# A change to a kernel

A Trainium2 kernel in raw Bass. Each change is traced through the code before it is run; then its result is given, and at the end why.

## The inputs

From the reference program:

~~~python
D_MODEL = 1024
BATCH = 1
SEQ = 512
DEPTH = 1
ROPE_THETA = 10000.0
NORM_EPS = 1e-6
Q_BLOCK = 128
DIFF_HEADS = 4
DIFF_HEAD_DIM = 64
DIFF_V_DIM = 2 * DIFF_HEAD_DIM
DIFF_WIDTH = DIFF_HEADS * DIFF_V_DIM
DIFF_QK_COLS = DIFF_HEADS * 2 * DIFF_HEAD_DIM
MLA_HEADS = 4
MLA_NOPE = 128
MLA_ROPE = 64
MLA_V = 128
MLA_Q_RANK = 384
MLA_KV_RANK = 256
MLA_WIDTH = MLA_HEADS * MLA_V
SPLIT_SIZES = (DIFF_QK_COLS, DIFF_QK_COLS, DIFF_WIDTH, DIFF_WIDTH,
               MLA_Q_RANK, MLA_KV_RANK, MLA_ROPE, MLA_WIDTH,
               D_MODEL, D_MODEL)
IN_COLS = sum(SPLIT_SIZES)
GRID_W = 64
CTX_LEN = 256
N_MIXERS = 2
N_HY_LAYERS = (DEPTH + N_MIXERS - 1) // N_MIXERS
N_ML_LAYERS = DEPTH // N_MIXERS
EPS = 1e-6
SHORT_W = 3
HY_EMB_BANDS = 16
HY_EMB_DIM = 1 + 2 * HY_EMB_BANDS
HY_FILTER_WIDTH = 64
HY_MAX_DECAY = math.log(1e-2) / 0.3
HY_MIN_DECAY = math.log(1e-2) / 1.5
ML_INNER = 2 * D_MODEL
ML_HEADS = 4
ML_HEAD_DIM = ML_INNER // ML_HEADS
ML_QKV_BLOCK = 4
def setup_inputs(seed=0):
    out = dict(first_inputs(seed))
    for name, value in second_inputs(seed + 1).items():
        if name != "x":
            out[name + "_2"] = value
    return out
def setup_inputs(seed=0):
    import zlib
    import numpy as np
    out = dict(_drawn_inputs(seed))
    spreads = {}
    factors = {'diff_lambda_q1': 8.0,
     'diff_lambda_k1': 5.835,
     'diff_lambda_q2': 200.0,
     'diff_lambda_k2': 2.683,
     'diff_subln': 4.235,
     'mla_q_norm': 8.0,
     'mla_kv_norm': 8.0,
     'mod_b_2': 3.383,
     'norm_g_2': 8.0,
     'final_g_2': 19.799,
     'hy_b_in_2': 8.0,
     'hy_sc_b_2': 8.0,
     'hy_f_b1_2': 8.0,
     'hy_f_b2_2': 7.698,
     'hy_f_b3_2': 7.082,
     'hy_freq_2': 8.0,
     'hy_b_out_2': 200.0,
     'ffn_conv_b_2': 59.027}
    for name, (base, spread) in spreads.items():
        noise = np.random.default_rng([zlib.crc32(name.encode()), seed]).standard_normal(out[name].shape)
        drawn = base * np.exp(spread * noise) if base else spread * noise
        out[name] = jnp.asarray(drawn.astype(out[name].dtype))
    for name, factor in factors.items():
        out[name] = (out[name] * factor).astype(out[name].dtype)
    return out
~~~

## The kernel

This version passes the check below. Parts that the changes do not touch are left out, as marked.

~~~python
from contextlib import ExitStack
import math
import numpy as np
import concourse.bass as bass
from concourse import mybir
F32 = mybir.dt.float32
BF16 = mybir.dt.bfloat16
F32R = mybir.dt.float32r
I32 = mybir.dt.int32
ALU = mybir.AluOpType
ACT = mybir.ActivationFunctionType
AX = mybir.AxisListType
P = 128
SEQ, D = 512, 1024
TT = SEQ // P
KD = D // P
NORM_EPS = 1e-6
HEADS = 4
HALF = 32
UNITS = 2 * HEADS
# ... lines 21 to 27 left out
ROWS, COLS = SEQ // 64, 64
# ... lines 29 to 33 left out
NF = SEQ // RES
# ... lines 35 to 39 left out
SLOT = 4096
LINE = 128
# ... lines 42 to 54 stand in the diff
PI_3 = float(np.float32(TWO_PI - PI_1 - PI_2))
ROUNDER = 1.5 * 2.0 ** 23
# ... lines 57 to 59 left out
for _name, _n in (("ident", P), ("norm_in", KD), ("norm_g1", KD), ("norm_g2", KD), ("q_norm", KQ), ("kv_norm", KKV),
                  ("hy_b_in", 24), ("hy_sc_w", 72), ("hy_sc_b", 24), ("conv_w", 9 * KF), ("conv_b", KF),
                  ("mod_b", MOD_TILES), ("minus_t", TT), ("f_b", 3), ("freq", 1), ("subln", 1)):
# ... lines 63 to 67 left out
for _name, _n in (("pos_emb", SEQ), ("f_w1", FW), ("f_w2", FW), ("f_w3", 2 * FW)):
# ... lines 69 to 77 left out
(C_DQ, C_DK, C_DV, C_LAT0, C_LAT1, C_DGATE, C_UQ, C_UKV, C_MGATE, C_GD0, C_GD1, C_GM0, C_GM1,
# ... lines 79 to 85 left out
BY_TOKENS = (C_DQ, C_DK, C_DV, C_LAT0, C_LAT1, C_DGATE, C_MGATE, C_WO0, C_WO1, C_HYO, C_HYO + 1)
LAT_W = (Q_RANK + KV_RANK + 2 * HALF) // 2
PIECE = SLOT // 4
NET_AFTER = (2, 4, 7)
PIECES = 4
# ... lines 91 to 97 stand in the diff
        if name not in sems:
            sems[name] = ctx.enter_context(nc.semaphore(name))
        return sems[name]
    with ctx:
# ... lines 102 to 114 left out
        def part(ap):
            pitch, n = ap.ap[0]
            first, column = divmod(ap.offset, pitch)
            a, b, twin = next(x for x in twins[ap.tensor.name] if x[0] <= column < x[1])
            return bass.AP(twin, first * (b - a) + column - a, [[b - a, n]] + [list(x) for x in ap.ap[1:]])
        x_sb = sb_twice("x_sb", [P, TT, D])
        hT = sb_twice("hT", [P, KD, SEQ])
        ring = sb_twice("ring", [P, RING, SLOT])
        mod_g = sb("mod_g", [P, 2, D])
        row = sb_twice("row", [P, D])
# ... lines 125 to 127 left out
        stat = sb("stat", [P, 96])
# ... lines 129 to 131 left out
        modc = sb("modc", [P, MOD_TILES])
        arena = sb_twice("arena", [P, 111 * 256], [(256 * a, 256 * b) for a, b in ((0, 44), (54, 70), (70, 111))])
        bank = [ctx.enter_context(nc.psum_tensor(f"bank{i}", [P, 512], F32))[:, :] for i in range(8)]
        def at(kb, n, tiles=None):
            ap = arena[:, int(kb * 256):int(kb * 256) + n]
            return ap if tiles is None else ap.rearrange("p (a b) -> p a b", a=tiles)
# ... lines 138 to 152 left out
        cqT = at(91, KQ * SEQ, KQ)
        ckv_low = at(89, 4096, KKV)[:, :, 0:SEQ]
        ckvT = at(71, KKV * SEQ, KKV)
        roped = [at(75, 2048, TT), at(83, 2048, TT)]
        kr2 = at(83, TT * P, TT)
        qr = at(85, 1024, TT)
# ... lines 159 to 165 stand in the diff
        probs1 = [at(54, 1280), at(59, 1280)]
        probs2 = at(64, 1280)
# ... lines 168 to 170 left out
        sgd = at(91, KD * SEQ, KD)
        sgm = at(32, KD * SEQ, KD)
        junk = at(54, D)
        x_norm = at(16, TT * D, TT)
        norm_row = at(48, D)
        fout = at(0, 2 * D)
        wout = [at(8, D), at(24, D)]
        wout_high = [at(12, D), at(28, D)]
        abs_sum = [at(70, 512), at(52, 512)]
        deltas = at(58, D)
        bias_row = at(107, D)[0:1, :]
        norm_half = [at(79, 512)[0:1, :], row[0:1, SEQ:D]]
# ... lines 183 to 187 left out
        h3T = row[:, 0:SEQ]
        rope_tmp = row[:, SEQ:D]
        fwd_tab = at(75, 1024, 8)
        inv_tab = at(79, 1024, 8)
# ... lines 192 to 197 left out
        x0c = at(0, KD * SEQ, KD)
# ... lines 199 to 222 left out
        MHALF, ONE, NLAM, RNORM, SUBLN = 64, 68, 69, 78, 86
        def st(c, n=1, parts=P):
            return stat[0:parts, c:c + n]
        def chunk(c):
            return ring[:, slot_of(c), :]
        def chunk_landed(eng, c, more=0):
            i = sum(slot_of(b) == slot_of(c) for b in range(C_DK, c + 1))
            eng.wait_ge(sem(f"chunk_landed{slot_of(c)}"), 16 * i + more)
# ... lines 231 to 240 left out
        FIRST_GATE = len(pieces)
        pieces += [(C_GD0, j, "fill_done", j + 5) for j in range(4)]
        pieces += [((C_GD1, C_GM0, C_GM1)[j // 4], j % 4, "gate_done", j + 1) for j in range(12)]
        FIRST_PD = len(pieces)
# ... lines 245 to 313 left out
        cq_low = chunk(C_UQ)[:, KQ * UQ_W:KQ * UQ_W + KQ * SEQ].rearrange("p (k t) -> p k t", k=KQ)
# ... lines 315 to 322 left out
        def _(sp):
            for m in range(TT):
                sp.dma_start(x_sb[:, m, :], x_d[m * P:(m + 1) * P, :]).then_inc(sem(f"x_in{m}"), 16)
            def load_chunk(c):
                before = [b for b in range(c) if slot_of(b) == slot_of(c)]
                if before:
                    name, count = chunk_used[before[-1]]
                    sp.wait_ge(sem(name), count)
                n = {C_UQ: KQ * UQ_W, C_UKV: KKV * UKV_W}.get(c, SLOT)
# ... lines 332 to 338 stand in the diff
            for c in range(C_DK, C_HYO + 2):
                if c != C_FOUT:
                    load_chunk(c)
                if c == C_WO0:
                    sp.wait_ge(sem("merge_done"), KD)
                    sp.dma_start(fout, stream_d[C_FOUT][:, 0:2 * D]).then_inc(sem("fout_in"), 16)
            for m in range(TT):
                sp.dma_start(x_sb[:, m, :], spill_d[m * P:(m + 1) * P, :]).then_inc(sem(f"x_in{m}"), 16)
            load_chunk(C_UP)
            load_chunk(C_UP + 1)
            with nc.sync.Fori(0, 7, 2) as past:
                for t in range(2):
                    c = C_UP + 2 + t
                    sp.wait_ge(sem("up_done"), 4 * past + 4 * (t + 1))
                    sp.dma_start(chunk(c), stream_d[past + c]).then_inc(sem(f"chunk_landed{slot_of(c)}"), 16)
            for c in range(C_UP + 10, N_CHUNKS):
                load_chunk(c)
            for m in range(TT):
                sp.wait_ge(sem("y_ready"), m + 1)
                sp.dma_start(out_d[m * P:(m + 1) * P, 512:D], out_tok[m][:, 512:D]).then_inc(sem("y_stored"), 16)
            sp.wait_ge(sem("y_stored"), 32 * TT)
        @block.tensor
        def _(pe):
            held = {}
            def take(b, name, count):
                if b in held and held[b] != (name, count):
                    pe.wait_ge(sem(held[b][0]), held[b][1])
                held[b] = (name, count)
# ... lines 367 to 580 left out
            def fill(u, qs=range(PIECES), last=True):
# ... lines 582 to 600 left out
                else:
                    pe.wait_ge(sem("piece_low"), FIRST_GATE + u - 4 + 1)
# ... lines 603 to 606 left out
            def values(u, between=None):
# ... lines 608 to 614 left out
                def weigh(i):
# ... lines 616 to 619 left out
                    product(bank[7][:, i * P:(i + 1) * P],
                            [(pT[i % 2][:, j * P:(j + 1) * P], v[:, j, h * P:(h + 1) * P])
                             for j in range(i + 1)]).then_inc(sem("pv_done"), 1)
# ... lines 623 to 634 left out
            def turn_output(u):
                pe.wait_ge(sem("o_ready"), u + 1)
# ... lines 637 to 689 left out
            for i in range(2 * KD):
                o = ((qT, kT), (qn, dv))[i // KD]
                d = i % KD
                if d == 0:
                    pe.wait_ge(sem("oT_low"), (HEADS, UNITS)[i // KD])
                if i % 2 == 0:
                    pe.wait_ge(sem("piece_low"), FIRST_PD + i // 2 + 1)
# ... lines 697 to 701 left out
            def abs_norm(n):
# ... lines 703 to 705 left out
                nc.tensor.matmul(bank[b][0:1, :], st(ONE), abs_sum[n], start=True, stop=True).then_inc(sem("norm_done"), 1)
# ... lines 707 to 777 left out
            def taps_spectrum(c):
# ... lines 779 to 784 left out
                take(1, "spec_copied", 2 * i + 1)
                transform(1, [table(2)], even, odd)
                take(0, "spec_read", i + 1)
                transform(0, [table(0)], even, odd)
                take(2, "spec_copied", 2 * i + 2)
                transform(2, [table(1), table(3)], even, odd)
                take(3, "spec_read", i + 1)
                transform(3, [table(1), minus_3], odd, even)
            def z_spectrum(c):
                pe.wait_ge(sem("zT_out"), 2 * c + 2)
                z = lambda res: zT[:, res, c * CH:(c + 1) * CH]
                for b, res in ((1, 2), (0, 0), (3, 3), (2, 1)):
                    take(b, "spec_read", Z_SPEC[c] + 1)
                    transform(b, [table(res)], z, z)
            def turn_normed(tag, src, k, banks):
# ... lines 800 to 804 left out
                take(b, f"{tag}_high", k + 1)
                turn(b, [src[:, m, k * P:(k + 1) * P] for m in range(TT)]).then_inc(sem(f"{tag}_turned"), 1)
            pe.wait_ge(sem("tables_in"), 32)
            taps_spectrum(0)
            def second_spectrum():
                pe.wait_ge(sem("n2_full"), KD)
                taps_spectrum(1)
# ... lines 812 to 826 stand in the diff
            first_tiles(FIRST_HYZ, x_low, 4, "hyz_done", "n2", lambda i: ("hyz_conv", i + 1),
# ... lines 828 to 832 left out
            def turn_z(c):
                pe.wait_ge(sem("z_ready"), c + 1)
                take(7, "zT_out", c + 1)
                z = z_buf[c % 2].rearrange("p (m r) -> p r m", r=RES)
                turn(7, [z[:, res, :] for res in range(RES)]).then_inc(sem("z_turned"), 1)
            def inverse(i):
                c, cs = i // 2, slice(i % 2 * P, (i % 2 + 1) * P)
                if i == 0:
                    pe.wait_ge(sem("tables_in"), 48)
                pe.wait_ge(sem("spec_read"), Z_SPEC[c] + 1)
                b = inverse_bank(i)
                take(b, "y_out", i + 1)
                for res in range(RES):
                    ins = product(bank[b][:, res * NF:(res + 1) * NF],
                                  [(uv_block(c, P_BLOCK[res])[:, cs], inv_tab[:, res, :]),
                                   (uv_block(c, Q_BLOCK[res])[:, cs], inv_tab[:, RES + res, :])])
# ... lines 849 to 855 stand in the diff
            for c in (1, 2):
# ... lines 857 to 914 left out
            first = PIECES + 8
# ... lines 916 to 931 left out
        def _(act):
            def wait(name, count):
                act.wait_ge(sem(name), count)
            def copy(out, in_):
                return nc.scalar.activation(out, in_, ACT.Copy)
            def split_high(p, past=0):
                if p < PIECES:
                    wait(f"first_landed{p}", 16)
                else:
                    chunk_landed(act, pieces[p][0], 4 * past)
                if p >= PIECES:
                    name, count = piece_done(p - PIECES)
                    wait(name, 2 * past + count)
                low, high = piece_parts(p)
                copy(part(high), low).then_inc(sem("piece_high"), 1)
            squares = [0]
            def square(x, c, name, i, scratch=junk):
# ... lines 949 to 951 left out
                assert squares[0] == squares_at(name, i)
                nc.scalar.activation(scratch[:, 0:x.shape[1]], x, ACT.Square, accum_out=st(c)).then_inc(sem("squares_done"), 1)
# ... lines 954 to 957 left out
            split_high(0)
            split_high(1)
            for k in range(KD):
                wait("n1_turned", k + 1)
# ... lines 962 to 969 stand in the diff
            def net_out(i):
# ... lines 971 to 984 left out
            def qk_out(i):
                wait("qk_turned", i + 1)
                if i < 4:
                    ins = nc.scalar.activation(qT[:, i, :], bank[i], ACT.Identity, scale=-DIFF_SCALE)
# ... lines 989 to 1016 stand in the diff
            for m in range(TT):
                square(lat[:, m, 0:Q_RANK], SS_L + m, "lat", 2 * m, cqT[:, 0, :])
# ... lines 1019 to 1028 stand in the diff
            dgate_out(0)
            dgate_out(1)
            for i in range(KQ + KKV):
# ... lines 1032 to 1037 left out
                    ins = nc.scalar.activation(part(cqT[:, i, :]), b, ACT.Identity, scale=sm("q_norm", i))
                else:
# ... lines 1040 to 1053 stand in the diff
                if h == 1:
                    for b in range(2):
# ... lines 1056 to 1062 left out
            def exps(u, maps=(0, 1)):
                latent = u >= HEADS
                base = 32 * (u % 2)
                for a in maps[0:1] if latent else maps:
# ... lines 1067 to 1071 left out
                    for i in range(TT):
# ... lines 1073 to 1075 left out
                        nc.scalar.activation(p, bank[b][:, c:c + n], ACT.Exp, bias=sums[:, base + 4 * a + i:base + 4 * a + i + 1],
                                             scale=-1.0,
                                             accum_out=sums[:, base + 8 + 4 * a + i:base + 9 + 4 * a + i]).then_inc(sem("exp_out"), 1)
            def output_squares(u):
# ... lines 1080 to 1083 left out
                for m in range(TT):
                    ins = nc.scalar.activation(o_sq[:, m, :], o[:, m, :], ACT.Square, accum_out=st(c + m))
# ... lines 1086 to 1089 left out
            def probs_out(u):
                for i in range(TT):
                    n = 4 * u + i
                    wait("p_turned", n + 1)
                    if n >= 2:
                        wait("pv_done", n - 1)
                    copy(pT[i % 2][:, 0:(i + 1) * P], bank[5 + i % 2][:, 0:(i + 1) * P]).then_inc(sem("pT_out"), 1)
            def output_out(u):
# ... lines 1098 to 1104 left out
                nc.scalar.activation(kT[:, u, :], bank[6], ACT.Identity, scale=st(SUBLN))
                nc.scalar.activation(part(qT[:, u, :]), bank[6], ACT.Identity, scale=st(SUBLN)).then_inc(sem("oT_out"), 1)
            for m in range(2):
                split_high(FIRST_MGATE + m)
            mv_out(0)
            exps(0, (0,))
            split_high(FIRST_MGATE + 2)
# ... lines 1112 to 1114 left out
            split_high(FIRST_MGATE + 3)
            mv_out(3)
            fill_out(0)
            for u in range(UNITS):
# ... lines 1119 to 1124 stand in the diff
                        output_squares(u)
                for p in GATE_PIECES[u]:
                    split_high(FIRST_GATE + p)
                if u >= 2:
                    output_out(u - 2)
                if u + 1 < UNITS:
                    fill_out(u + 1)
            act.dma_start(early, early_d).then_inc(sem("early_in"), 16)
            split_high(FIRST_GATE + 6)
            split_high(FIRST_GATE + 7)
            for i in range(12):
                if i - 2 in NET_AFTER:
                    net_out(NET_AFTER.index(i - 2))
                split_high(FIRST_GATE + 8 + i)
                wait("gate_done", i + 1)
                dst = sgd[:, 4 + i, :] if i < 4 else sgm[:, i - 4, :]
                nc.scalar.activation(dst, bank[i % 4], ACT.Sigmoid).then_inc(sem("gate_out"), 1)
                if i in (1, 2):
# ... lines 1143 to 1151 stand in the diff
            wait("gate_done", 12)
# ... lines 1153 to 1167 stand in the diff
            for d in range(KD):
                if d < KD - 1:
                    wait("merge_out", KD + d + 1)
                if d == KD - 1:
                    split_high(FIRST_WO + PIECES - 1)
                    wait("merge_out", KD + d + 1)
                copy(part(hT[:, d, :]), sgd[:, d, :]).then_inc(sem("sgd_high"), 1)
                if d in (1, 3, 5):
                    split_high(FIRST_WO + d // 2)
# ... lines 1177 to 1196 left out
            def square_x2(m):
                wait("x2_ready", m + 1)
                act.dma_start(spill_d[m * P:(m + 1) * P, :], x_sb[:, m, :]).then_inc(sem(f"x_in{m}"), 16)
# ... lines 1200 to 1206 left out
            split_high(FIRST_WO + PIECES)
            abs_out(1)
            decay_out(3)
            for p in range(FIRST_WO + PIECES + 1, FIRST_HYZ):
                split_high(p)
# ... lines 1212 to 1220 left out
            split_high(FIRST_HYZ)
            square_x1(TT - 1)
# ... lines 1223 to 1228 stand in the diff
                wait("spec_done", 4 * n + 1)
# ... lines 1230 to 1237 left out
            def high_out(tag, s, banks, ks=range(KD)):
                for k in ks:
                    wait(f"{tag}_turned", k + 1)
                    nc.scalar.activation(part(hT[:, k, :]), bank[banks[k % len(banks)]], ACT.Identity,
                                         scale=modc[:, (2 * s + 1) * KD + k:(2 * s + 1) * KD + k + 1],
                                         bias=modc[:, 2 * s * KD + k:2 * s * KD + k + 1]).then_inc(sem(f"{tag}_high"), 1)
            spec_first(0)
            split_high(FIRST_HYZ + 2)
            spec_second(0)
            split_high(FIRST_HYZ + 3)
# ... lines 1248 to 1257 left out
            def hyz_out(i):
# ... lines 1259 to 1262 left out
                split_high(FIRST_HYZ + PIECES + i)
            def hyx_out(i):
                wait("hyx_done", i + 1)
                hy_out(x0c[:, i, :], hyx_bank(i), i, "hyx_out")
                split_high(FIRST_HYX + PIECES + i)
# ... lines 1268 to 1282 left out
            hyz_out(3)
# ... lines 1284 to 1295 stand in the diff
                z_out(2 * c)
# ... lines 1297 to 1314 left out
            for p in range(FIRST_HYO + PIECES, FIRST_UP):
                split_high(p)
# ... lines 1317 to 1319 left out
            for p in range(FIRST_UP, FIRST_UP + 2):
                split_high(p)
            for m in range(TT):
                wait("hyo_out", TT + m + 1)
                square(x_sb[:, m, 512:D], SS + m, "x3", m)
            act.dma_start(row[:], rows_d[2:3, :].partition_broadcast(P).rearrange("p a d -> p (a d)")).then_inc(sem("row_in"), 16)
            split_high(FIRST_UP + 2)
            split_high(FIRST_UP + 3)
# ... lines 1328 to 1341 left out
            def silu(j, past=0):
                wait("conv_done", past + j)
                c = conv[(j - 1) % 2]
                nc.scalar.activation(c, c, ACT.Silu).then_inc(sem("silu_out"), 1)
# ... lines 1346 to 1355 left out
            for p in range(FIRST_DOWN + 4, len(pieces)):
                split_high(p)
            def store_left(m):
                wait("x_rs", 2 * TT + m + 1)
                nc.scalar.activation(out_tok[m][:, 0:512], out_tok[m][:, 0:512], ACT.Copy, scale=st(RS_L + m)).then_inc(sem("y_left"), 1)
                wait("y_left", m + 1)
                act.dma_start(out_d[m * P:(m + 1) * P, 0:512], out_tok[m][:, 0:512]).then_inc(sem("y_stored"), 16)
# ... lines 1363 to 1365 left out
            for m in range(TT):
                wait("down_out", TT + m + 1)
                square(x_sb[:, m, 512:D], SS_L + m, "x4", m, x4_squares)
# ... lines 1369 to 1372 left out
        def _(pool):
            steps = [0]
            def wait(name, count):
                pool.wait_ge(sem(name), count)
            def link(ins):
                steps[0] += 1
                ins.then_inc(sem("pool_step"), 1)
                pool.wait_ge(sem("pool_step"), steps[0])
            def rsqrt(dst, src, n, width, name):
                link(nc.gpsimd.tensor_scalar(st(dst, n), st(src, n), 1.0 / width, NORM_EPS, ALU.mult, ALU.add))
                nc.gpsimd.tensor_tensor(st(dst, n), st(dst, n), st(MHALF, n), ALU.pow).then_inc(sem(name), 1)
            def mean_left(left, name):
                wait("squares_done", squares_at(name, TT - 1))
                link(nc.gpsimd.tensor_scalar(st(left, TT), st(left, TT), 1.0 / D, NORM_EPS, ALU.mult, ALU.add))
            def rsqrt_sum(dst, src, left, name):
                link(nc.gpsimd.tensor_scalar(st(dst), st(src), 1.0 / D, st(left), ALU.mult, ALU.add))
                nc.gpsimd.tensor_tensor(st(dst), st(dst), st(MHALF), ALU.pow).then_inc(sem(name), 1)
            link(nc.gpsimd.memset(st(MHALF, 4), -0.5))
            nc.gpsimd.memset(st(ONE), 1.0).then_inc(sem("one_ready"), 1)
# ... lines 1392 to 1399 stand in the diff
                rsqrt(RS_L + 4, SS_L + 4, 4, KV_RANK, "roots")
            def head_roots(h):
                wait("o_ss", h + 1)
                rsqrt(RS_H + 4 * (h % 2), SS_H + 4 * (h % 2), 4, P, "roots")
            def subtract(low, high):
                return nc.gpsimd.tensor_tensor(part(low), low, part(high), ALU.subtract)
# ... lines 1406 to 1427 stand in the diff
            def z_product(c):
# ... lines 1429 to 1439 left out
            def sum_wout(n):
                for d, op in ((0, ALU.add), (1, ALU.subtract)):
                    nc.gpsimd.tensor_tensor(wout[n][:, 512 * d:512 * d + 512], fout[:, 512 * n:512 * n + 512],
                                            fout[:, D + 512 * n:D + 512 * n + 512], op).then_inc(sem("wout_sum"), 1)
# ... lines 1444 to 1456 left out
            def root_x1(m):
                wait("squares_done", squares_at("x1", m))
                rsqrt(RS + m, SS + m, 1, D, "x_rs")
# ... lines 1460 to 1516 left out
        def _(dve):
            steps = [0]
            V = nc.vector
            def wait(name, count):
                dve.wait_ge(sem(name), count)
            def link(ins):
                steps[0] += 1
                ins.then_inc(sem("dve_step"), 1)
                dve.wait_ge(sem("dve_step"), steps[0])
# ... lines 1526 to 1539 left out
            for m in range(TT):
                wait("roots", m + 1)
                V.tensor_scalar(x1_norm[:, m, :], x_sb[:, m, :], st(RS + m), None, ALU.mult).then_inc(sem("n1_scaled"), 1)
# ... lines 1543 to 1635 left out
            V.tensor_scalar(st(SUBLN), sm("subln", 0), 1.0 - LAMBDA_INIT, None, ALU.mult).then_inc(sem("subln_ready"), 1)
# ... lines 1637 to 1653 left out
            def combine(u):
# ... lines 1655 to 1657 left out
                if u >= HEADS:
                    for i in range(TT):
                        V.reciprocal(r1[:, i:i + 1], sums[:, base + 8 + i:base + 9 + i]).then_inc(sem("probs_ready"), 1)
                    return
                weighted = sums[:, base + 16:base + 20]
                V.reciprocal(r1, sums[:, base + 8:base + 12])
                link(V.tensor_scalar(weighted, sums[:, base + 8:base + 12], st(NLAM), None, ALU.mult))
                wait("exp_out", exps_before(u + 1))
                link(V.reciprocal(ratio, sums[:, base + 12:base + 16]))
                link(V.tensor_tensor(ratio, ratio, weighted, ALU.mult))
# ... lines 1668 to 1671 left out
            def output(u):
                base = 32 * (u % 2)
                o = o_tok[u % 2]
                wait("pv_done", 4 * u + 4)
# ... lines 1676 to 1679 left out
            def gate_output(u):
                h, o = u % HEADS, o_tok[u % 2]
                wait("o_read", u + 1)
                if u < HEADS:
                    wait("roots", TT + 2 + u + 1)
                    r = st(RS_H + 4 * (u % 2), 4).unsqueeze(2).broadcast_to([P, TT, P])
                    link(V.tensor_tensor(o, o, r, ALU.mult))
# ... lines 1687 to 1691 left out
                V.tensor_tensor(o, o, g[:, :, h * P:(h + 1) * P], ALU.mult).then_inc(sem("o_ready"), 1)
            def split_output(u):
                high, low = ((qn, dv) if u >= HEADS else (qT, kT))
# ... lines 1695 to 1702 stand in the diff
                    c = modc[:, (2 * s + 1) * KD:(2 * s + 2) * KD]
                    ins = V.scalar_tensor_tensor(out=c, in0=c, scalar=1.0, in1=small[:, SMALL[name]], op0=ALU.add, op1=ALU.mult)
                ins.then_inc(sem("modc_ready"), 1)
            wait("lambda_exps", 1)
            link(V.tensor_scalar(st(NLAM), sums[:, 61:62], sums[:, 60:61], LAMBDA_INIT, ALU.subtract, ALU.subtract))
# ... lines 1708 to 1712 left out
            for u in range(UNITS - 1):
# ... lines 1714 to 1716 left out
                for p in GATE_PIECES[u]:
                    split_low(FIRST_GATE + p)
# ... lines 1719 to 1722 left out
            gate_output(UNITS - 2)
            split_output(UNITS - 4)
# ... lines 1725 to 1733 stand in the diff
                    net_layer(NET_AFTER.index(p - FIRST_GATE - 7))
# ... lines 1735 to 1738 left out
            for d in range(KD):
                wait("merge_done", d + 1)
# ... lines 1741 to 1746 stand in the diff
                link(V.tensor_tensor(bank[d], sgm[:, d, :], bank[d], ALU.mult))
                V.tensor_tensor(sgd[:, d, :], sgd[:, d, :], bank[d], ALU.add).then_inc(sem("merge_out"), 1)
                if d in (3, 5):
# ... lines 1750 to 1755 stand in the diff
                wait("abs_ready", 2 * i + 2)
                ins = V.tensor_tensor(both if t else a, both, abs_tap(i, 1), ALU.max)
                if t:
                    link(ins)
# ... lines 1760 to 1762 left out
            def bias_tap(n):
                s = slice(n * 512, n * 512 + 512)
                wait("norm_done", n + 1)
                V.tensor_copy(norm_half[n], bank[NORM_BANK[n]][0:1, :]).then_inc(sem("norm_read"), 1)
                wait("norm_read", n + 1)
                link(V.tensor_tensor(bias_row[:, s], bias_row[:, s], norm_half[n], ALU.mult))
# ... lines 1769 to 1772 left out
            link(V.tensor_tensor(hy_mid[:], small[:, SMALL["hy_b_in"]],
# ... lines 1774 to 1799 left out
            def scale_n2(m):
                wait("x2_rs", m + 1)
                wait("x2_ready", m + 1)
                V.tensor_scalar(x_norm[:, m, :], x_sb[:, m, :], st(RS2 + m), None, ALU.mult).then_inc(sem("n2_scaled"), 1)
# ... lines 1804 to 1836 left out
            def input_full(tag, s, banks, x, ks=range(KD)):
                for k in ks:
                    wait(f"{tag}_high", k + 1)
                    V.tensor_scalar(x[:, k, :], bank[banks[k % len(banks)]], modc[:, (2 * s + 1) * KD + k:(2 * s + 1) * KD + k + 1],
                                    modc[:, 2 * s * KD + k:2 * s * KD + k + 1], ALU.mult, ALU.add).then_inc(sem(f"{tag}_full"), 1)
# ... lines 1842 to 1881 left out
            def pointwise(c, beside):
# ... lines 1883 to 1904 left out
                first = step(by_first(ma, x, k_ab[:, 0:2, cs]))
# ... lines 1906 to 1918 left out
                first = step(by_first(ma, u, k_cd[:, 0:2, cs]))
# ... lines 1920 to 1950 left out
            def short_conv(out, b, tile):
# ... lines 1952 to 1954 left out
                return V.scalar_tensor_tensor(out=out[:, 0:SEQ - 1], in0=bank[b][:, 1:SEQ], scalar=w(2), in1=out[:, 0:SEQ - 1],
# ... lines 1956 to 1962 left out
            def inverse_out(i):
# ... lines 1964 to 1967 left out
                V.scalar_tensor_tensor(out=x, in0=y, scalar=st(RNORM + i), in1=x, op0=ALU.mult,
# ... lines 1969 to 1986 left out
            hyz_conv(2)
# ... lines 1988 to 1997 stand in the diff
                hyz_conv(4 * c + 4)
                hyz_conv(4 * c + 5)
# ... lines 2000 to 2005 stand in the diff
                    inverse_out(1)
# ... lines 2007 to 2013 left out
            wait("row_in", 16)
            wait("modg_in", 16)
            link(V.tensor_tensor(row[:], row[:], mod_g[:, 0, :], ALU.mult))
            for m in range(TT):
                wait(f"x_in{m}", 64)
                link(V.tensor_tensor(x_sb[:, m, :], x_sb[:, m, :], row[:], ALU.add))
            for i in range(2 * TT + 1):
                if i < 2 * TT:
# ... lines 2022 to 2025 left out
                    link(V.tensor_tensor(t, bank[(i + 4) % 8], mod_g[:, 0, s], ALU.mult))
                    V.tensor_tensor(x_sb[:, m, s], x_sb[:, m, s], t, ALU.add).then_inc(sem("hyo_out"), 1)
                if i > TT:
# ... lines 2029 to 2031 left out
                    V.tensor_scalar(x_norm[:, m, :], x_sb[:, m, :], st(RS + m), None, ALU.mult).then_inc(sem("n3_scaled"), 1)
# ... lines 2033 to 2064 left out
            for i in range(2 * TT + 1):
                if i < 2 * TT:
# ... lines 2067 to 2073 left out
                    wait("row_in", 32)
                    link(V.tensor_tensor(out_tok[m][:, s], x_sb[:, m, s], row[:, s], ALU.mult))
                if i > TT:
                    m = i - TT - 1
                    wait("x_rs", 2 * TT + m + 1)
                    V.tensor_scalar(out_tok[m][:, 512:D], out_tok[m][:, 512:D], st(RS_L + m), None, ALU.mult).then_inc(sem("y_ready"), 1)
# ... lines 2080 to 2101 left out
def kernel(**inputs):
# ... lines 2103 to 2155 left out
    for name, v, n in (("norm_in", a["norm_in"][0], KD), ("norm_g1", a["norm_g_2"][0, 0], KD),
# ... lines 2157 to 2160 left out
                       ("mod_b", a["mod_b_2"][0, by_use], MOD_TILES)):
# ... lines 2162 to 2182 left out
    arrays = {
        "x_in": a["x"][0], "pos_in": np.ascontiguousarray(a["positions"][0].reshape(TT, P).T.astype(np.int32)),
        "weights_in": stream, "mod_w_in": mod, "cond_in": a["c_2"], "small_in": small, "early_in": early,
        "rowed_in": rowed, "masks_in": masks.reshape(P, 2 * P).astype(ml_dtypes.bfloat16),
        "tables_in": _transform_tables(), "deltas_in": deltas, "rows_in": rows,
    }
    arrays = {k: np.ascontiguousarray(v) for k, v in arrays.items()}
    nc = _bacc.Bacc("TRN2", target_bir_lowering=False, num_devices=1)
    args = [nc.dram_tensor(k, v.shape, mybir.dt.from_np(v.dtype), kind="ExternalInput").ap() for k, v in arrays.items()]
# ... lines 2192 to 2197 stand in the diff
~~~

## The check

Each version is built for the chip and then run in the instruction-level simulator with its race detector on. The run must end, and the outputs must be finite and agree with the reference within bounds. A version can fail by a data race, a semaphore race, a deadlock, NaN or inf, wrong values, a read of memory that it has not written, or a refusal by the build. The simulator fills memory that was never written with NaN and refuses most reads of bytes that still belong to an earlier tile. The race detector takes semaphore waits and drains, with what follows from them, as order. Queue order serves between TensorE's matmuls and transposes, except in the row-tile case below; on another engine it does not order a compute instruction's write after an earlier compute instruction's read, whatever the distance. It also counts as data races, when nothing orders them, two engines on one PSUM bank and 32-partition quadrant, reads included; two matmuls from different row tiles of one tiling mode into one bank and quadrant; and two Pool instructions in which different Q7 cores both read or both write the same 16 partitions, the cores being counted from each operand's start partition. A wait on an engine's compute instruction covers its earlier compute instructions. Most reads of SBUF or PSUM bytes last written under another tensor's name are refused, padding included.

## Change 1, to the kernel above

~~~diff
--- before.py
+++ after.py
@@ -42,13 +42,13 @@
 RING = 3
 MASKED = 1e30
 MOD_TILES = 6 * KD
-MOD_BUFFERS = 4
-LATENT_ROOTS_AFTER = 34
+MOD_DVE = 18
+MOD_POOL = MOD_TILES - MOD_DVE
+DVE_LOAD_AFTER = (2, 3, 5, 7, 8, 10, 12, 13, 15, 17, 19, 20, 22, 24, 25, 27)
+MOD_SUMS_AFTER_GATE = (0, 0, 2, 1, 2, 2, 1, 2, 2, 1, 2, 1)
+MOD_SUMS_AFTER_PIECE = (3, 3, 4, 4)
 GATE_PIECES = ((), (), (0,), (1,), (2,), (3,), (4, 5), ())
 UQ_W, UKV_W = 768, 1024
-MOD_BY_PIECE = {4: (0, 0), 5: (0, 0), 6: (0, 3), 7: (3, 7), 8: (7, 8), 9: (8, 10), 10: (10, 12), 11: (12, 15), 12: (15, 16),
-                13: (16, 18), 14: (18, 18), 15: (21, 23), 16: (23, 23), 17: (23, 25), 18: (25, 26), 19: (26, 26),
-                20: (30, 30), 21: (30, 30), 22: (30, 32), 23: (32, 32)}
 TWO_PI = 2.0 * math.pi
 PI_1 = 6.28125
 PI_2 = float(np.float32(np.round((TWO_PI - PI_1) * 2 ** 20) / 2 ** 20))
@@ -91,7 +91,7 @@
 def slot_of(c):
     return RING - 1 if c == C_FOUT else (c if c < C_FOUT else c - 1) % (RING - 1)
 def build_program(nc, x_d, pos_d, stream_d, mod_d, cond_d, small_d, early_d, rowed_d, masks_d,
-                  tables_d, deltas_d, rows_d, spill_d, mod_row_d, out_d):
+                  tables_d, deltas_d, rows_d, spill_d, norm_row_d, mod_row_d, out_d):
     ctx = ExitStack()
     sems = {}
     def sem(name):
@@ -159,7 +159,8 @@
         dgate = at(75, 2048, TT)
         mgate = at(83, 2048, TT)
         cond_row = mod_g[:, 0, :]
-        modw = [at(99, D), at(103, D), at(65, D), mod_g[:, 1, :]]
+        modw_pool = [mod_g[:, 1, :], at(65, D), at(69, D)]
+        modw_dve = [at(75, D), at(79, D)]
         x1_norm = at(75, TT * D, TT)
         rowed = at(107, N_ROWED)
         cos_t, sin_t, nsin_t = (at(109 + 0.5 * i, 128) for i in range(3))
@@ -332,7 +333,6 @@
                 sp.dma_start(chunk(c)[:, 0:n], stream_d[c][:, 0:n]).then_inc(sem(f"chunk_landed{slot_of(c)}"), 16)
             for p in range(PIECES):
                 sp.dma_start(piece_parts(p)[0], stream_d[C_DQ][:, p * PIECE:(p + 1) * PIECE]).then_inc(sem(f"first_landed{p}"), 16)
-            sp.dma_start(cond_row, cond_d.partition_broadcast(P).rearrange("p a d -> p (a d)")).then_inc(sem("cond_in"), 16)
             sp.dma_start(rowed, rowed_d).then_inc(sem("constants_in"), 16)
             sp.dma_start(pos_sb[:], pos_d).then_inc(sem("constants_in"), 16)
             sp.dma_start(masks[:], masks_d.rearrange("p (a b) -> p a b", a=2)).then_inc(sem("constants_in"), 16)
@@ -812,15 +812,6 @@
                 abs_norm(1)
             def turn_n2(k):
                 turn_normed("n2", x_norm, k, N2_BANKS)
-            def norms_by_channel():
-                pe.wait_ge(sem("norm_read"), 2)
-                take(2, "rnorm_read", 1)
-                for n in range(2):
-                    for c in range(4):
-                        j = 4 * n + c
-                        ins = nc.tensor.matmul(bank[2][:, j:j + 1], norm_half[n][:, c * P:(c + 1) * P],
-                                               stat[0:1, ONE:ONE + 1], start=True, stop=True)
-                    ins.then_inc(sem("rnorm_done"), 1)
             def late_taps(i):
                 if i % 2:
                     taps_spectrum(2 + i // 2)
@@ -849,7 +840,6 @@
                 ins.then_inc(sem("y_done"), 1)
             turn_z(0)
             hyz(4)
-            norms_by_channel()
             turn_z(1)
             hyz(5)
             z_spectrum(0)
@@ -962,8 +952,6 @@
                 nc.scalar.activation(part(hT[:, k, :]), bank[k % 4], ACT.Identity, scale=sm("norm_in", k)).then_inc(sem("n1_high"), 1)
                 if k in (1, 3):
                     split_high(2 + k // 2)
-            wait("cond_in", 16)
-            nc.scalar.activation(cond_row, cond_row, ACT.Silu).then_inc(sem("cond_ready"), 1)
             for i, t in enumerate((sin_t, cos_t)):
                 wait("angle_ready", i + 1)
                 nc.scalar.activation(t, t, ACT.Sin).then_inc(sem("rope_table"), 1)
@@ -989,28 +977,25 @@
                 else:
                     ins = copy(kT[:, i - 4, :], bank[i - 4])
                 ins.then_inc(sem("qk_out"), 1)
-            def mod_sums(first, end):
-                for j in range(first, end):
+            mod_sums_done = [0]
+            def mod_sums(n):
+                for j in range(mod_sums_done[0], mod_sums_done[0] + n):
                     wait("mod_scaled", j + 1)
-                    w = modw[j % MOD_BUFFERS]
+                    w = modw_pool[j % len(modw_pool)]
                     nc.scalar.activation(w, w, ACT.Copy, accum_out=modc[:, j:j + 1]).then_inc(sem("mod_summed"), 1)
+                mod_sums_done[0] += n
             for p in range(4, 15):
                 split_high(p)
-                mod_sums(*MOD_BY_PIECE[p])
             for i in range(8, 12):
                 input_out(i)
-            mod_sums(18, 21)
             for i in range(4):
                 qk_out(i)
             for p in range(15, 20):
                 split_high(p)
-                mod_sums(*MOD_BY_PIECE[p])
             for i in range(12, 16):
                 input_out(i)
-            mod_sums(26, 30)
             for p in range(20, 24):
                 split_high(p)
-                mod_sums(*MOD_BY_PIECE[p])
             for i in range(16, 20):
                 input_out(i)
             wait("in_out", 12)
@@ -1019,10 +1004,8 @@
                 square(lat[:, m, Q_RANK:Q_RANK + KV_RANK], SS_L + 4 + m, "lat", 2 * m + 1, cqT[:, 0, :])
             for i in range(4, 8):
                 qk_out(i)
-            mod_sums(32, 36)
             for k in range(KQ):
                 split_high(FIRST_UQ + k)
-                mod_sums(36 + k, 37 + k)
             def dgate_out(m):
                 wait("dgate_done", tile_done(4, m))
                 nc.scalar.activation(dgate[:, m, :], bank[4 + m], ACT.Silu).then_inc(sem("dgate_out"), 1)
@@ -1040,14 +1023,11 @@
                     ins = nc.scalar.activation(part(ckvT[:, i - KQ, :]), b, ACT.Identity, scale=sm("kv_norm", i - KQ))
                 ins.then_inc(sem("lat_out"), 1)
             dgate_out(3)
-            mod_sums(39, 43)
             split_high(FIRST_UKV)
             for h in range(HEADS):
                 wait("latq_done", TT + h + 1)
                 nc.scalar.activation(qn[:, h, :], bank[4 + h], ACT.Identity, scale=-MLA_SCALE).then_inc(sem("qn_out"), 1)
-                mod_sums(43 + h, 44 + h)
             split_high(FIRST_UKV + 1)
-            mod_sums(47, 48)
             for h in range(HEADS):
                 wait("latk_done", h + 1)
                 copy(kn[:, h, :], bank[4 + h]).then_inc(sem("latk_out"), 1)
@@ -1119,6 +1099,8 @@
                 probs_out(u)
                 if u == HEADS:
                     nc.scalar.activation(mgate, mgate, ACT.Silu).then_inc(sem("mgate_ready"), 1)
+                    wait("cond_in", 16)
+                    nc.scalar.activation(cond_row, cond_row, ACT.Silu).then_inc(sem("cond_ready"), 1)
                 if u + 1 < UNITS:
                     exps(u + 1)
                     if u < HEADS:
@@ -1143,9 +1125,7 @@
                     output_out(UNITS - 3 + i)
                 if i == 2:
                     nc.scalar.activation(sgd[:, 0:4, :], sgd[:, 0:4, :], ACT.Sigmoid).then_inc(sem("sgd_ready"), 1)
-            wait("gates_ready", 1)
-            act.dma_start(mod_row_d.rearrange("a (t p) -> p (a t)", p=P), modc[:, 4 * KD:MOD_TILES],
-                          allow_slow_non_contiguous=True).then_inc(sem("mod_row_out"), 16)
+                mod_sums(MOD_SUMS_AFTER_GATE[i])
             act.dma_start(norm_row, rows_d[0:1, :].partition_broadcast(P).rearrange("p a d -> p (a d)")).then_inc(sem("norm_row_in"), 16)
             wait("o_ready", UNITS)
             act.dma_start(bias_row, rows_d[3:4, :]).then_inc(sem("filter_rows_in"), 16)
@@ -1153,15 +1133,16 @@
             for m in range(TT):
                 act.dma_start(x_sb[:, m, :], x_d[m * P:(m + 1) * P, :]).then_inc(sem(f"x_in{m}"), 16)
             split_high(FIRST_PD + 4)
+            mod_sums(MOD_SUMS_AFTER_PIECE[0])
             act.dma_start(minus[:], tables_d[:, 2048:2304]).then_inc(sem("tables_in"), 16)
-            act.dma_start(at(75, 1024), tables_d[:, 0:1024]).then_inc(sem("tables_in"), 16)
-            wait("mod_row_out", 16)
-            act.dma_start(mod_g[:].rearrange("p a b -> p (a b)"),
-                          mod_row_d.partition_broadcast(P).rearrange("p a d -> p (a d)")).then_inc(sem("modg_in"), 16)
+            for p in range(FIRST_PD + 5, FIRST_PD + 8):
+                split_high(p)
+                mod_sums(MOD_SUMS_AFTER_PIECE[p - FIRST_PD - 4])
+            assert mod_sums_done[0] == MOD_POOL
             wait("h3_ready", 1)
             act.dma_start(deltas, deltas_d.partition_broadcast(P).rearrange("p a d -> p (a d)")).then_inc(sem("filter_rows_in"), 16)
-            for p in range(FIRST_PD + 5, FIRST_PD + 8):
-                split_high(p)
+            wait("mod_dve_done", MOD_DVE)
+            act.dma_start(at(75, 1024), tables_d[:, 0:1024]).then_inc(sem("tables_in"), 16)
             def wout_split(n):
                 wait("wout_sum", 2 * n + 2)
                 copy(part(wout_high[n]), wout[n]).then_inc(sem("wout_high"), 1)
@@ -1223,6 +1204,9 @@
             square_x2(TT - 2)
             split_high(FIRST_HYZ + 1)
             square_x2(TT - 1)
+            wait("gates_ready", 1)
+            act.dma_start(mod_row_d.rearrange("a (t p) -> p (a t)", p=P), modc[:, 4 * KD:MOD_TILES],
+                          allow_slow_non_contiguous=True).then_inc(sem("mod_row_out"), 16)
             def spec_first(n):
                 if n:
                     wait("spec_read", n)
@@ -1284,12 +1268,20 @@
             spec_copy(K_SPEC[3])
             z_out(0)
             hyz_out(4)
-            wait("rnorm_done", 2)
-            act.dma_start(inv_tab, tables_d[:, 1024:2048].rearrange("p (a b) -> p a b", a=8)).then_inc(sem("tables_in"), 16)
-            act.dma_start(row[:], rows_d[1:2, :].partition_broadcast(P).rearrange("p a d -> p (a d)")).then_inc(sem("row_in"), 16)
+            wait("norm_read", 2)
+            for n in range(2):
+                act.dma_start(norm_row_d[:, n * 512:n * 512 + 512], norm_half[n]).then_inc(sem("norm_row_out"), 16)
             z_out(1)
             hyz_out(5)
             spec_copy(Z_SPEC[0])
+            wait("norm_row_out", 32)
+            act.dma_start(st(RNORM, KD), norm_row_d.rearrange("a (k p) -> p (a k)", p=P),
+                          allow_slow_non_contiguous=True).then_inc(sem("norm_cols_in"), 16)
+            wait("mod_row_out", 16)
+            act.dma_start(mod_g[:].rearrange("p a b -> p (a b)"),
+                          mod_row_d.partition_broadcast(P).rearrange("p a d -> p (a d)")).then_inc(sem("modg_in"), 16)
+            act.dma_start(inv_tab, tables_d[:, 1024:2048].rearrange("p (a b) -> p a b", a=8)).then_inc(sem("tables_in"), 16)
+            act.dma_start(row[:], rows_d[1:2, :].partition_broadcast(P).rearrange("p a d -> p (a d)")).then_inc(sem("row_in"), 16)
             for c in (1, 2):
                 hyz_out(4 * c + 2)
                 hyz_out(4 * c + 3)
@@ -1392,8 +1384,15 @@
             for m in range(TT):
                 wait("squares_done", squares_at("n1", m))
                 rsqrt(RS + m, SS + m, 1, D, "roots")
-            def load_mod(j):
-                pool.dma_start(modw[j % MOD_BUFFERS], mod_d[:, j * D:(j + 1) * D]).then_inc(sem(f"modw_in{j % MOD_BUFFERS}"), 16)
+            def load_pool(j):
+                b = j % len(modw_pool)
+                pool.dma_start(modw_pool[b], mod_d[:, j * D:(j + 1) * D]).then_inc(sem(f"modw_in{b}"), 16)
+            def load_dve(j):
+                if j >= len(modw_dve):
+                    wait("mod_dve_done", j - len(modw_dve) + 1)
+                a = (MOD_POOL + j) * D
+                b = j % len(modw_dve)
+                pool.dma_start(modw_dve[b], mod_d[:, a:a + D]).then_inc(sem(f"modw_dve_in{b}"), 16)
             def latent_roots():
                 wait("squares_done", squares_at("lat", 7))
                 rsqrt(RS_L, SS_L, 4, Q_RANK, "roots")
@@ -1406,22 +1405,27 @@
             def split_low(p, past=0):
                 wait("piece_high", past + (p + 1))
                 subtract(*piece_parts(p)).then_inc(sem("piece_low"), 1)
-            chunk_landed(pool, C_DK)
-            for j in range(MOD_BUFFERS - 1):
-                load_mod(j)
+            latent_roots()
+            pool.dma_start(cond_row, cond_d.partition_broadcast(P).rearrange("p a d -> p (a d)")).then_inc(sem("cond_in"), 16)
+            for h in range(HEADS):
+                head_roots(h)
             wait("cond_ready", 1)
-            for j in range(MOD_TILES):
-                w = modw[j % MOD_BUFFERS]
-                wait(f"modw_in{j % MOD_BUFFERS}", 16 * (j // MOD_BUFFERS + 1))
-                nc.gpsimd.tensor_tensor(w, w, cond_row, ALU.mult).then_inc(sem("mod_scaled"), 1)
-                if j + MOD_BUFFERS - 1 < MOD_TILES:
+            load_pool(0)
+            wait("o_ready", HEADS)
+            load_dve(0)
+            load_dve(1)
+            wait("pv_done", 4 * UNITS)
+            load_pool(1)
+            for j in range(MOD_POOL):
+                b = j % len(modw_pool)
+                wait(f"modw_in{b}", 16 * (j // len(modw_pool) + 1))
+                nc.gpsimd.tensor_tensor(modw_pool[b], modw_pool[b], cond_row, ALU.mult).then_inc(sem("mod_scaled"), 1)
+                if j + 2 < MOD_POOL:
                     if j:
                         wait("mod_summed", j)
-                    load_mod(j + MOD_BUFFERS - 1)
-                if j == LATENT_ROOTS_AFTER:
-                    latent_roots()
-            for h in range(HEADS):
-                head_roots(h)
+                    load_pool(j + 2)
+                if j in DVE_LOAD_AFTER:
+                    load_dve(len(modw_dve) + DVE_LOAD_AFTER.index(j))
             def hid_low_out(j):
                 wait("hid_high", j + 1)
                 subtract(hid[:, j, :], hid_high(j)).then_inc(sem("hid_low"), 1)
@@ -1695,8 +1699,15 @@
                 high, low = high[:, u % HEADS, :], low[:, u % HEADS, :]
                 wait("oT_out", u + 1)
                 V.tensor_tensor(part(low), low, part(high), ALU.subtract).then_inc(sem("oT_low"), 1)
+            def mod_tile(j):
+                b = j % len(modw_dve)
+                wait(f"modw_dve_in{b}", 16 * (j // len(modw_dve) + 1))
+                c = MOD_POOL + j
+                V.scalar_tensor_tensor(out=modw_dve[b], in0=modw_dve[b], scalar=1.0, in1=cond_row, op0=ALU.mult, op1=ALU.mult,
+                                       accum_out=modc[:, c:c + 1]).then_inc(sem("mod_dve_done"), 1)
             def modulation():
-                wait("mod_summed", MOD_TILES)
+                wait("mod_summed", MOD_POOL)
+                wait("mod_dve_done", MOD_DVE)
                 V.tensor_tensor(modc[:], modc[:], small[:, SMALL["mod_b"]], ALU.add).then_inc(sem("gates_ready"), 1)
                 wait("gates_ready", 1)
                 for s, name in enumerate(("norm_g1", "norm_g2")):
@@ -1725,9 +1736,10 @@
             output(UNITS - 1)
             gate_output(UNITS - 1)
             split_output(UNITS - 3)
-            modulation()
+            wait("cond_ready", 1)
             for p in range(FIRST_GATE + 6, FIRST_PD + 4):
                 split_low(p)
+                mod_tile(p - FIRST_GATE - 6)
                 if p in (FIRST_GATE + 8, FIRST_GATE + 9):
                     split_output(p - FIRST_GATE + UNITS - 10)
                 if p - FIRST_GATE - 7 in NET_AFTER:
@@ -1741,6 +1753,7 @@
                 V.tensor_tensor(sgd[:, d, :], sgd[:, d, :], bank[d], ALU.mult).then_inc(sem("merge_out"), 1)
                 if d % 2:
                     split_low(FIRST_PD + 4 + d // 2)
+                    mod_tile(FIRST_PD - FIRST_GATE - 2 + d // 2)
             for d in range(KD):
                 wait("merge_done", KD + d + 1)
                 wait("merge_out", KD + d)
@@ -1750,6 +1763,7 @@
                     split_low(FIRST_WO + (d - 3) // 2)
             split_low(FIRST_WO + 2)
             split_low(FIRST_WO + 3)
+            modulation()
             def add_abs(i):
                 n, t = i // 4, i % 4
                 a, both = abs_sum[n], abs_tap(i, 0)
@@ -1988,10 +2002,6 @@
             hyz_conv(3)
             taps_groups(3)
             hyz_conv(4)
-            wait("rnorm_done", 2)
-            V.reciprocal(st(RNORM, KD), bank[2][:, 0:KD]).then_inc(sem("rnorm_read"), 1)
-            wait("rnorm_read", 1)
-            link(V.tensor_scalar(st(RNORM, KD), st(RNORM, KD), 2.0 / (2 * SEQ), None, ALU.mult))
             hyz_conv(5)
             pointwise(0, lambda j: hyz_conv(6 + j))
             for c in (1, 2):
@@ -2000,6 +2010,9 @@
                 pointwise(c, lambda j: hyz_conv(4 * c + 6 + j))
             hyx_conv(0)
             hyx_conv(1)
+            wait("norm_cols_in", 16)
+            link(V.reciprocal(st(RNORM, KD), st(RNORM, KD)))
+            link(V.tensor_scalar(st(RNORM, KD), st(RNORM, KD), 2.0 / (2 * SEQ), None, ALU.mult))
             inverse_out(0)
             def last_beside(j):
                 if j:
@@ -2192,6 +2205,7 @@
     out = nc.dram_tensor("y_out", (SEQ, D), F32, kind="ExternalOutput").ap()
     spill = nc.dram_tensor("x_spill", (SEQ, D), F32, kind="Internal").ap()
     mod_row = nc.dram_tensor("mod_row", (1, 2 * D), F32, kind="Internal").ap()
-    build_program(nc, *args, spill, mod_row, out)
+    norm_row = nc.dram_tensor("norm_row", (1, D), F32, kind="Internal").ap()
+    build_program(nc, *args, spill, norm_row, mod_row, out)
     r = _run(nc, [arrays], core_ids=[0])
     return r.results[0]["y_out"].reshape(1, SEQ, D)
~~~

### Trace

1. Hunks in order.
- Constants: MOD_TILES = 48, MOD_DVE = 18, MOD_POOL = 30, a 16-entry load schedule and two tables of sum counts. MOD_BY_PIECE goes.
- `norm_row_d` joins the signature.
- Buffers: `modw_pool` is mod_g[1], 65..69 KiB and 69..73 KiB. `modw_dve` is 75..79 and 79..83.
- SP loses the `cond_in` load.
- PE loses `norms_by_channel` (bank 2, `rnorm_done`).
- ACT: the early Silu of cond moves to u == 4. Mod sums move to the gate loop and the PD pieces. The mod_row, mod_g, fwd, inv and row DMAs move, and a norm round trip through DRAM appears.
- Pool: roots come first, then the loads and the product loop.
- DVE: `mod_tile` after low splits, `modulation()` later, RNORM from `norm_cols_in`.
- Host: a (1, D) Internal tensor, passed between spill and mod_row, matching the signature.

2. Do the counts close? Gate sums are 0+0+2+1+2+2+1+2+2+1+2+1 = 16 and piece sums are 3+3+4+4 = 14, giving 30, as the assert requires. DVE loads are 2 + 16 = 18. FIRST_PD = FIRST_GATE + 16, so the split loop runs `mod_tile` 0..13. The merge loop gives 14 + d//2 for d = 1, 3, 5, 7, so 14..17. Columns 30..47 come from DVE and 0..29 from ACT, and `a = (MOD_POOL + j) * D` matches.

3. Pool buffer reuse. At j, load j+2 enters buffer (j+2)%3, which tile j-1 held, and `wait("mod_summed", j)` covers it. At j = 0 buffer 2 is fresh. At j = 27 tile 29 goes to buffer 2, held by 26, with 27 sums waited for. `modw_in` for j+3 is issued at iteration j+1, after Pool waited for tile j, so no count mixes. For DVE, load j waits for `mod_dve_done` j-1, that is tile j-2 complete, and that tile had waited for its own 16.

4. Can the new interlock deadlock? Tile k on DVE (T_k) follows split_low(FG+6+k). Its load follows Pool iteration L[k] = 2, 3, 5, 7, 8, 10, 12, 13, 15, 17, 19, 20, 22, 24, 25, 27, which needs that many sums. Cumulative sums after gate i = 2..11 are 2, 3, 5, 7, 8, 10, 12, 13, 15, 16. So T_k for k = 2..10 needs ACT at i = k and gate_done k+1, hence the low piece FG+4+k, which DVE splits before T_{k-2}.

5. Net layers inside that chain: ACT reaches net_out 0, 1, 2 at i = 4, 6, 9. DVE runs net_layer at p = FG+9, 11, 14, after T3, T5 and T8. T3 needs i = 3, T5 needs i = 5 and T8 needs i = 8, each ahead of the matching net_out. T4, T6 and T9 come after. No cycle is visible there; the net bodies are left out.

6. The late tiles. T11 (17) and T12 (19) need the first piece group, cumulative 19, after split_high(PD+4), which by `piece_done` would want merge_done 2 and so low FG+16, split before T10. T13 and T14 (20, 22) need cumulative 22: merge_done 4, low FG+17, before T11. T15 and T16 (24, 25) need 26: merge_done 6, low FG+18. T17 (27) needs 30: merge_done 8, low FG+19, before T13. The first merge loop needs only banks 0..7.

7. The reverse direction: sums pass through Pool iterations that wait for DVE tiles. Sums to 5 pass load 3, needing T1. Sums to 15 pass load 9, needing T7. Sums to 22 pass iteration 20, needing T11, which needs 17 sums only. Sums to 30 pass load 17, needing T15, which needs 24. Each is earlier, so the order is well-founded. ACT's `wait("mod_dve_done", MOD_DVE)` comes after all 30 sums and the split of PD+7, which is all DVE needs from ACT to finish the first merge loop.

8. The front of Pool. The cond load follows latent_roots; ACT waits for cond_in at u == 4. Pool's head_roots keep `roots` at TT + 2 + u + 1. `pv_done` 32 needs no modulation value. The later Pool jobs printed, `sum_wout` and `hid_low_out` among them, follow the loop as before. Would a net stage need `hid_low_out`? Its indexed `hid` has no printed net consumer; the body is left out.

9. Memory reuse. 75..83 held `dgate`, last read by gate_output(3), and `wait("o_ready", HEADS)` covers it. 65..69 overlaps probs2, used by differential units only; `pv_done` 32 lies behind it. 69..73 overlaps ckvT (71..75), consumed before the units' products. Tenants in the omitted lines 168-170 and the places of `early` and the net scratch cannot be checked. Later, fwd_tab at 75 waits for all 18 tiles, and abs_sum[0] at 70 is written after `modulation()`, which waits for 30 sums.

10. mod_g. The reload of both halves waits for mod_row_out, whose DMA waits for `gates_ready`, behind mod_summed 30 and mod_dve_done 18. So cond_row's readers and buffer 0's users are done. The store reads modc 32..47, while the scale steps write columns 8..15 and 24..31. The printed mod_g reader waits for `modg_in`.

11. Norm round trip. `wait("norm_read", 2)` covers both DVE copies. Two [1, 512] stores fill norm_row, ACT waits for 32 before reading it back, and column k, partition p gets element 128k+p, the old 4n+c order. The Trainium skill's DMA page asks for exactly that completion wait between dependent DMAs. RNORM covers 78..85, below SUBLN = 86. DVE waits for norm_cols_in and links reciprocal and scale; inverse_out follows.

12. Do inv_tab (79..83) and row overwrite readers? They overlap norm_half[0] and norm_half[1]; the stores are complete by norm_row_out 32. DVE's bias_tap reads precede the conv work that ACT's z_out and hyz_out depend on. PE reads of h3T in row precede z_spectrum(0), and ACT's spec_copy(Z_SPEC[0]) comes before these DMAs. tables_in 32 cannot be met by the third load, issued only after PE passed that wait.

13. Removed waits: `rnorm_done` and `rnorm_read` lose both producer and all printed waiters. With the bank 2 `take` gone, the held entry stays at its earlier occupant, so the next taker still waits for that one.

14. Operands. The DVE scalar_tensor_tensor has two SBUF fp32 inputs, both starting at partition 0, so the quadrant hang of the Trainium skill's VectorE page does not apply. Its accumulator gives the row sum if the accumulator adds; the skill does not say which operation it uses, and the pattern is a normal dot product. Pool reads only SBUF.

15. Weighing: counts, interlocks and reuse close on the printed lines. The riskiest new access is the Pool load into 69..73 beside unseen unit buffers, closed as far as shown by `wait("pv_done", 4 * UNITS)`. The forecast is a pass, with unseen arena tenants as the remaining risk.

Verdict before the run: it passes the check (chance of passing: 80 in 100).

### Result

The version passed the check. It also gave the right result on a Trainium2 chip.

## Why change 1 passed

A near version deadlocked:

~~~text
DeadlockException: Deadlock detected!
simulate(): machine quiescent with 7 timeline(s) still parked — deadlock:
  Core 0: ACT waits for DVE, DVE waits for PL, PL waits for ACT.
  The program has branches, so an instruction said to be still to come may never run.
  Core 0: ACT is stuck at I-5564 (DMACopy, kernel.py:1139): h3_ready (Sem170) is 0 and must be >= 1. DVE I-7487 (TensorTensor, kernel.py:1748) would add 1, but comes 1 instruction after I-7485, where DVE is stuck.
[cut]
~~~

From that version to this one:

~~~diff
--- before.py
+++ after.py
@@ -1136,10 +1136,10 @@
             mod_sums(MOD_SUMS_AFTER_PIECE[0])
             act.dma_start(minus[:], tables_d[:, 2048:2304]).then_inc(sem("tables_in"), 16)
-            wait("h3_ready", 1)
-            act.dma_start(deltas, deltas_d.partition_broadcast(P).rearrange("p a d -> p (a d)")).then_inc(sem("filter_rows_in"), 16)
             for p in range(FIRST_PD + 5, FIRST_PD + 8):
                 split_high(p)
                 mod_sums(MOD_SUMS_AFTER_PIECE[p - FIRST_PD - 4])
             assert mod_sums_done[0] == MOD_POOL
+            wait("h3_ready", 1)
+            act.dma_start(deltas, deltas_d.partition_broadcast(P).rearrange("p a d -> p (a d)")).then_inc(sem("filter_rows_in"), 16)
             wait("mod_dve_done", MOD_DVE)
             act.dma_start(at(75, 1024), tables_d[:, 0:1024]).then_inc(sem("tables_in"), 16)
@@ -1754,4 +1754,5 @@
                 if d % 2:
                     split_low(FIRST_PD + 4 + d // 2)
+                    mod_tile(FIRST_PD - FIRST_GATE - 2 + d // 2)
             for d in range(KD):
                 wait("merge_done", KD + d + 1)
~~~

The place most likely to break is the ACT–Pool–DVE ring around `wait("h3_ready", 1)`. By `MOD_SUMS_AFTER_GATE` and the first entry of `MOD_SUMS_AFTER_PIECE`, ACT has done 16 + 3 = 19 sums once `split_high(FIRST_PD + 4)` is past. In the near version it waited for `h3_ready` there. DVE's last tile in the gate loop is `mod_tile(13)`. Its load is issued after Pool iteration 20, behind `wait("mod_summed", 20)`, one sum more than ACT had done.

The message fits: ACT parks at `h3_ready`, DVE waits for Pool, Pool waits for ACT, and the TensorTensor that raises `h3_ready` follows the place where DVE is stuck. That I-7485 is tile 13 is likely; the message does not name its wait.

In this version the remaining 3 + 4 + 4 sums come first, and `assert mod_sums_done[0] == MOD_POOL` stands before the wait, so Pool can pass iteration 20.

By the shown lines the near version also made no tiles 14 to 17, so even with `h3_ready` moved it would have stopped: Pool's `load_dve(16)`, after iteration 25, waits for `mod_dve_done` 15 where only 14 come, and ACT's last four sums need Pool iterations 26 to 29, so ACT would not even reach `wait("mod_dve_done", MOD_DVE)`; this was not run, since the ring stops the near version earlier. `mod_tile(FIRST_PD - FIRST_GATE - 2 + d // 2)` supplies them. The rule is the code's: no engine may wait for a value whose producer needs that engine's later increments.

The trace in hindsight. Steps 4, 6 and 7 decided it: the sums 16, 19, 22, 26, 30 set against Pool iterations 17 to 27 recount correctly, and step 2's 14 + 4 tiles give `MOD_DVE`. The weak place is an omission: step 7 covers ACT's `wait("mod_dve_done", MOD_DVE)` but never tests `wait("h3_ready", 1)`, where the near version stopped, and step 15 ranks a memory reuse as riskiest. Steps 5, 6, 8 and 9 rested partly on left-out net bodies, `piece_done` and arena tenants; step 9's claim about probs2 users is an inference from `for a in maps[0:1] if latent else maps`, the lines that use probs2 being left out. The passing check settles these doubts and step 14's accumulator for the simulator; the chip's right result supports them there.

To carry over. When sums, products and loads are spread over three in-order engines, count at every cross-engine wait how many increments the waiting engine has already issued, and compare that with what the awaited producer's chain needs. Count the consumer calls against the final total too.
